# A change to a kernel

A Trainium2 kernel in Tile. Each change is traced through the code before it is run; then its result is given, and at the end why.

## The inputs

From the reference program:

~~~python
D_MODEL = 2048
BATCH = 1
SEQ = 256
DEPTH = 1
HEAD_DIM = 128
NSA_HEADS = 8
NSA_KV_HEADS = 2
NSA_GROUP = NSA_HEADS // NSA_KV_HEADS
CMP_BLOCK = 32
CMP_STRIDE = 16
CMP_HIDDEN = 256
SEL_BLOCK = 64
SEL_TOP = 8
WINDOW = 512
MLA_HEADS = 8
MLA_Q_RANK = 384
MLA_KV_RANK = 256
MLA_NOPE_DIM = 128
MLA_ROPE_DIM = 64
MLA_V_DIM = 128
ROPE_THETA = 10000.0
D_FF = 5632
Q_BLOCK = 128
EPS = 1e-6
NEG = -1e30
FORCE_SCORE = 1e4
NSA_WIDTH = NSA_HEADS * HEAD_DIM
MLA_WIDTH = MLA_HEADS * MLA_V_DIM
MIX_WIDTH = NSA_WIDTH + MLA_WIDTH
NSA_KV_WIDTH = NSA_KV_HEADS * HEAD_DIM
MLA_QK_DIM = MLA_NOPE_DIM + MLA_ROPE_DIM
IN_SPLITS = (NSA_WIDTH,) + (NSA_KV_WIDTH,) * 6 + (NSA_HEADS * 3, MLA_Q_RANK, MLA_KV_RANK, MLA_ROPE_DIM)
IN_DIM = sum(IN_SPLITS)
kernel_name = "hybrid_nsa_mla_macaron_layer"
~~~

The reference program's inputs, by name, type and shape:

~~~text
x: float32 [1, 256, 2048]
ffn1_norm: float32 [1, 2048]
ffn1_w_gate: float32 [1, 2048, 5632]
ffn1_w_up: float32 [1, 2048, 5632]
ffn1_w_down: float32 [1, 5632, 2048]
mix_norm: float32 [1, 2048]
w_in: float32 [1, 2048, 3288]
nsa_q_norm: float32 [1, 128]
nsa_k_norm: float32 [1, 3, 128]
nsa_cmp_pos_k: float32 [1, 32, 128]
nsa_cmp_w1_k: float32 [1, 4096, 256]
nsa_cmp_w2_k: float32 [1, 256, 128]
nsa_cmp_pos_v: float32 [1, 32, 128]
nsa_cmp_w1_v: float32 [1, 4096, 256]
nsa_cmp_w2_v: float32 [1, 256, 128]
mla_q_a_norm: float32 [1, 384]
mla_w_uq: float32 [1, 384, 1536]
mla_kv_a_norm: float32 [1, 256]
mla_w_ukv: float32 [1, 256, 2048]
mla_q_norm: float32 [1, 192]
mla_k_norm: float32 [1, 192]
out_norm_nsa: float32 [1, 1024]
out_norm_mla: float32 [1, 1024]
w_out: float32 [1, 2048, 2048]
ffn2_norm: float32 [1, 2048]
ffn2_w_gate: float32 [1, 2048, 5632]
ffn2_w_up: float32 [1, 2048, 5632]
ffn2_w_down: float32 [1, 5632, 2048]
~~~

## The kernel

This version passes the check below. Parts that the changes do not touch are left out, as marked.

~~~python
from contextlib import ExitStack
import numpy as np
import concourse.bass as bass
from concourse import mybir
F32 = mybir.dt.float32
F32R = mybir.dt.float32r
I32 = mybir.dt.int32
AF = mybir.ActivationFunctionType
ALU = mybir.AluOpType
PSUM = bass.MemoryType.PSUM
P = 128
T = 256
D = 2048
C = D // P
FF = 5632
NF = FF // P
CH = 11
NCH = NF // CH
EPS = 1e-6
BIG = -1e30
RAW, SPLIT, ACC = 4, 4, 4
NEVER = 1e9
G_FFN1, G_MIX, G_FFN2 = 0, 16, 32
G_ONSA, G_OMLA, G_CKV, G_CQ = 48, 56, 64, 66
G_NQ, G_NK, G_MQ, G_MK = 69, 70, 73, 74
NPAR = 75
def _layout(inp):
    f = {k: np.asarray(v)[0] for k, v in inp.items()}
    o = {}
    def cols(v, n):
        return v.reshape(n, P).T
    o["x"] = f["x"].T.reshape(C, P, T).transpose(1, 0, 2)
    o["par"] = np.concatenate(
        [cols(f["ffn1_norm"], 16), cols(f["mix_norm"], 16), cols(f["ffn2_norm"], 16),
         cols(f["out_norm_nsa"], 8), cols(f["out_norm_mla"], 8), cols(f["mla_kv_a_norm"], 2),
         cols(f["mla_q_a_norm"], 3), cols(f["nsa_q_norm"], 1), f["nsa_k_norm"].T,
         cols(f["mla_q_norm"][:P], 1), cols(f["mla_k_norm"][:P], 1)], axis=1)
    o["rgain"] = np.stack([np.broadcast_to(f[n][P:], (P, 64)) for n in ("mla_q_norm", "mla_k_norm")], axis=1)
    w = np.stack([f["ffn1_w_gate"][:, :2 * P], f["ffn1_w_up"][:, :2 * P]], axis=1)
    o["first"] = w.reshape(4, 4, P, 2, 2, P).transpose(0, 2, 1, 4, 3, 5).reshape(4, P, 4 * 4 * P)
    for n in ("ffn1", "ffn2"):
        for m in ("gate", "up"):
            w = f[f"{n}_w_{m}"]
            o[f"{n}_{m}"] = w.reshape(C, P, NF, P).transpose(2, 1, 0, 3).reshape(NF, P, C * P)
        w = f[f"{n}_w_down"]
        o[f"{n}_down"] = w.reshape(NCH, CH, P, C, P).transpose(0, 3, 2, 1, 4).reshape(NCH, C, P, CH * P)
    w = f["w_in"]
    def rows4(lo, hi):
        return w[:, lo:hi].reshape(4, 4, P, hi - lo).transpose(0, 2, 1, 3).reshape(4, P, 4 * (hi - lo))
    o["w_q"] = np.stack([rows4(0, 512), rows4(512, 1024)])
    o["w_cmp"] = w[:, 1024:1536].reshape(C, P, 4, P).transpose(2, 1, 0, 3).reshape(4, P, C * P)
    o["w_sel"] = rows4(1536, 2048)
    o["w_win"] = rows4(2048, 2560)
    o["w_gcq"] = rows4(2560, 2968)
    o["w_ckv"] = rows4(2968, 3288)
    for n in "kv":
        o[f"w1{n}"] = f[f"nsa_cmp_w1_{n}"].reshape(4, 8, P, 256).transpose(0, 2, 1, 3).reshape(4, P, 8 * 256)
        o[f"w2{n}"] = f[f"nsa_cmp_w2_{n}"].reshape(2, P, P).transpose(1, 0, 2)
    o["pos"] = np.stack([f["nsa_cmp_pos_k"].T, f["nsa_cmp_pos_v"].T], axis=1)
    o["w_uq"] = f["mla_w_uq"].reshape(3, P, 4, 384).transpose(2, 1, 0, 3).reshape(4, P, 3 * 384)
    o["w_ukv"] = f["mla_w_ukv"].reshape(2, P, 4, 512).transpose(2, 1, 0, 3).reshape(4, P, 2 * 512)
    o["w_out"] = f["w_out"].reshape(2, 8, P, 8, 256).transpose(0, 3, 2, 1, 4).reshape(2, 8, P, 8 * 256)
    o["ident"] = np.eye(P, dtype=np.float32)
    o["fold"] = np.concatenate([np.eye(64), np.eye(64)]).astype(np.float32)
    i = np.arange(P)[:, None]
    j = np.arange(T)[None, :]
    ok0, ok1 = j[:, :P] <= i, j <= i + P
    dist = np.concatenate([np.where(ok0, j[:, :P] - i, 0), np.where(ok1, j - i - P, 0)], axis=1)
    okay = np.concatenate([ok0, ok1], axis=1)
    slopes = 2.0 ** (-np.arange(1, 9, dtype=np.float32))
    o["mask"] = np.where(okay, 0.0, BIG).astype(np.float32)
    o["alibi"] = np.where(okay[None], slopes[:, None, None] * dist[None], BIG).astype(np.float32)
    n = np.arange(32)
    t = np.arange(T)
    okc = (n[None, :] < 15) & (n[None, :] * 16 + 31 <= t[:, None])
    bc = np.where(okc[:, None, :], -slopes[None, :, None] * (t[:, None] - (n * 16 + 15.5)[None, :])[:, None, :], BIG)
    o["alibi_c"] = bc.reshape(2, P, 2, 4, 32).transpose(1, 2, 0, 3, 4).astype(np.float32)
    o["okc"] = (t >= 31).reshape(2, P).T.astype(np.float32)
    inv = np.float32(10000.0) ** (-np.arange(32, dtype=np.float32) / np.float32(32))
    ang = t.astype(np.float32)[:, None] * inv[None, :]
    cs = np.stack([np.cos(ang), np.sin(ang)], axis=1).astype(np.float32)
    o["rot"] = np.concatenate([cs, cs], axis=2).reshape(2, P, 2, 64).transpose(1, 2, 0, 3)
    return {k: np.ascontiguousarray(v) for k, v in o.items()}
def _emit(tc, a, out, phases=("ffn1", "mix", "ffn2"), dbg=None):
    with ExitStack() as es:
        es.enter_context(tc.manual_schedule())
        _Layer(tc, a, out, es, phases, dbg).run()
class _Engine:
    def __init__(self, layer, eng, cost):
        self.layer, self.eng, self.cost, self.clk = layer, eng, cost, 0.0
    def __getattr__(self, name):
        f = getattr(self.eng, name)
        def call(*args, **kw):
            r = f(*args, **kw)
            aps = [x for x in args if isinstance(x, bass.AP)]
            ins = aps[1:] + [v for k, v in kw.items() if k not in ("out", "accum_out") and isinstance(v, bass.AP)]
            out = kw["out"] if "out" in kw else aps[0]
            n = 1
# ... lines 99 to 104 left out
            for x in ins:
                l.seen[x.tensor.name] = self.clk + 0.1
            if "accum_out" in kw:
                self.clk += 0.06
                l.wrote(kw["accum_out"], self.clk + 0.2)
            return r
        setattr(self, name, call)
        return call
class _Layer:
    def __init__(self, tc, a, out, es, phases, dbg):
        self.tc, self.nc, self.a, self.out, self.phases = tc, tc.nc, a, out, phases
        self.es = es
        self.cp = es.enter_context(tc.tile_pool(name="cp", bufs=1))
        self.wp = es.enter_context(tc.tile_pool(name="wp", bufs=1))
        self.sp = es.enter_context(tc.tile_pool(name="sp", bufs=1))
        self.ps = es.enter_context(tc.tile_pool(name="ps", bufs=1, space=PSUM))
        self.live, self.n_sq, self.dma, self.ev, self.side, self.times, self.seen, self.used = 0, 0, 0.0, {}, [], {}, {}, {}
        self.pe = _Engine(self, tc.nc.tensor, None)
        self.S = _Engine(self, tc.nc.scalar, lambda name, n: 0.07 + n * 0.000833)
        self.V = _Engine(self, tc.nc.vector, lambda name, n: 0.07 + n * 0.00104)
        self.G = _Engine(self, tc.nc.gpsimd, lambda name, n: 0.28 + n * 0.002)
    def span(self, ap):
        step, lo = ap.ap[0][0], ap.offset
        lo = lo % step if step else lo
        return lo, lo + sum(s * (n - 1) for s, n in ap.ap[1:]) + 1
    def wrote(self, ap, t):
        d = self.times.setdefault(ap.tensor.name, {})
        d[self.span(ap)] = t
    def when(self, ap):
        lo, hi = self.span(ap)
        return max((t for (a, b), t in self.times.get(ap.tensor.name, {}).items() if a < hi and lo < b), default=0.0)
    def mark(self, key, *aps):
        self.ev[key] = max([self.pe.clk] + [self.when(x) for x in aps])
    def at(self, *keys):
        return lambda: max(self.ev.get(k, NEVER) for k in keys)
    def fresh(self, *aps):
        return max(self.when(x) for x in aps)
    def room(self, n):
        return lambda: 0.0 if self.live + n <= ACC else NEVER
    def spawn(self, gen, last=False):
        self.side.insert(len(self.side) if last else 0, [0.0, gen])
    def weave(self, x, y, n=2):
        todo = [x, y]
        while todo:
            g = todo.pop(0)
            to = self.n_used + n
            while self.n_used < to:
                w = next(g, StopIteration)
                if w is StopIteration:
                    g = None
                    break
                yield w
            if g is not None:
                todo.append(g)
    def go(self, dense, until=None):
        dense, hold = list(dense), 0.0
        def due(w):
            return w() if callable(w) else w
        def step(gen):
            w = next(gen, StopIteration)
            return 0.0 if w is None else w
        while dense or (self.side if until is None else until not in self.ev):
            now = self.pe.clk
            while self.half and self.when(self.half[0][1]) <= now:
                self.finish()
            while self.arrived() <= now:
                self.ahead()
            for t in self.side:
                if due(t[0]) <= now:
                    t[0] = step(t[1])
                    if t[0] is StopIteration:
                        self.side.remove(t)
                    break
            else:
                if dense and due(hold) <= now:
                    hold = step(dense[0])
                    if hold is StopIteration:
                        dense.pop(0)
                        hold = 0.0
                else:
                    self.pe.clk = min([due(t[0]) for t in self.side] + ([due(hold)] if dense else [])
                                      + [self.when(x[1]) for x in self.half[:1]] + [self.arrived()])
                    assert self.pe.clk < NEVER, "nothing can go on"
    def bank(self, tag, bufs):
        t = self.ps.tile([P, 512], F32, name=f"ps_{tag}", tag=tag, bufs=bufs)
        self.used.setdefault(tag, []).append(t.tensor.name)
        return t
    def slot(self, tag="t", n=1, bufs=2):
        u = self.used.get(tag, [])[-bufs:]
        return max([self.seen.get(x, 0.0) for x in u[:max(0, len(u) + n - bufs)]], default=0.0)
    def acc(self):
        self.live += 1
        return self.bank("acc", ACC)
    def mm(self, out, l, r, start, stop):
        n = 1
        for s in r.shape[1:]:
            n *= s
        self.pe_time(n / 2400 if r.dtype == F32R else max(n, 64) / 600, l, r, out)
        self.nc.tensor.matmul(out, l, r, start=start, stop=stop)
    def pe_time(self, t, l, r, out):
        self.pe.clk = max(self.pe.clk, self.when(l), self.when(r)) + t + 0.0025
        self.wrote(out, self.pe.clk + 0.2)
    def turn(self, out, src, ident=None):
        self.pe_time(0.107, src, src, out)
        self.nc.tensor.transpose(out, src, self.ident if ident is None else ident)
    def mm3(self, out, L, R, start, stop):
        self.mm(out, L[0], R[0], start, False)
        self.mm(out, L[0], R[1], False, False)
        self.mm(out, L[1], R[0], False, stop)
    def mm2(self, out, L, R, start, stop):
        self.mm(out, L[0], R, start, False)
        self.mm(out[:, 0], L[1], R[:, 0], False, stop)
    def split(self, hi, lo, src, gain=None):
        nc = self.nc
        if gain is None:
            self.S.copy(hi, src)
            self.V.tensor_sub(lo, src, hi.bitcast(F32))
        else:
            self.S.activation(hi, src, AF.Copy, scale=gain)
            self.V.scalar_tensor_tensor(lo, src, gain, hi.bitcast(F32), op0=ALU.mult, op1=ALU.subtract)
    def rsqrt(self, y, v, tag, shape):
        V, G = self.V, self.G
        t = self.sp.tile(shape, F32, name="nw_t", tag=f"nw_{tag}")
        V.tensor_scalar(y.bitcast(I32), v.bitcast(I32), 1, None, op0=ALU.logical_shift_right)
        V.tensor_scalar(y.bitcast(I32), y.bitcast(I32), -1.0, float(0x5F3759DF), op0=ALU.mult, op1=ALU.add)
        G.tensor_scalar(v, v, -0.5, None, op0=ALU.mult)
        for _ in range(3):
            G.tensor_mul(t, y, y)
            G.tensor_mul(t, t, v)
            G.tensor_scalar(t, t, 1.5, None, op0=ALU.add)
            G.tensor_mul(y, y, t)
    def weights(self):
        a = self.a
        seq, self.pairs = [], set()
        H = C // 2 * P
        def ffn(n):
            for k in range(NCH):
                for i in range(CH):
                    if n == "ffn1" and k == 0 and i < 2:
                        seq.extend((a["first"][2 * i + q], [512, 512, 1024] if i + q == 0 else [1024, 1024])
                                   for q in range(2))
                        continue
                    for m in ("gate", "up"):
                        seq.append((a[f"{n}_{m}"][k * CH + i], [H, H]))
                self.pairs.add(len(seq))
                for d in range(C):
                    seq.append((a[f"{n}_down"][k, d], [6 * P, 5 * P]))
        def rows(x, w):
            for i in range(4):
                seq.append((x[i], [2 * w, 2 * w]))
        if "ffn1" in self.phases:
            ffn("ffn1")
        if "mix" in self.phases:
            rows(a["w_cmp"], 512)
            for x, y in (("w_sel", "w1k"), ("w_win", "w1v")):
                for i in range(4):
                    seq.append((a[x][i], [1024, 1024]))
                    seq.append((a[y][i], [1024, 1024]))
            rows(a["w_q"][0], 512)
            rows(a["w_gcq"], 408)
            rows(a["w_ckv"], 320)
            rows(a["w_q"][1], 512)
            for i in range(4):
                seq.append((a["w_uq"][i], [768, 384]))
                seq.append((a["w_ukv"][i], [1024]))
            for h in range(2):
                for i in range(8):
                    seq.append((a["w_out"][h, i], [1024, 1024]))
        if "ffn2" in self.phases:
            ffn("ffn2")
        self.seq = seq
        self.parts = [(r, sum(s[:i]), n, i + 1 == len(s)) for r, (_, s) in enumerate(seq) for i, n in enumerate(s)]
        at = 0
        while at < len(self.parts):
            if seq[self.parts[at][0]][1] == [6 * P, 5 * P] and self.parts[at][0] in self.pairs:
                p = self.parts[at:at + 6]
                self.parts[at:at + 6] = p[0::2] + p[1::2]
                at += 5
            at += 1
        self.raw, self.done, self.before, self.half = {}, {}, {}, []
        self.n_load = self.n_split = self.n_used = 0
    def fetch(self, out, src, free=0.0):
        self.nc.sync.dma_start(out, src)
        n = 1
        for x in out.shape:
            n *= x
        self.dma = max(self.dma, max(free, self.pe.clk) + 1.5) + n * 4 / 360e3
        self.wrote(out, self.dma + 0.1)
    def load(self, free=0.0):
        if self.n_load < len(self.seq):
            ap, s = self.seq[self.n_load]
            t = self.wp.tile([P, 2048], F32, name="raw", tag="raw", bufs=RAW)
            self.raw[self.n_load] = t
            if self.n_load:
                self.fetch(t[:, :sum(s)], ap, free)
            self.n_load += 1
    def arrived(self):
        if self.n_split >= min(self.n_used + SPLIT, len(self.parts)):
            return NEVER
        r, lo, n, _ = self.parts[self.n_split]
        return self.when(self.raw[r][:, lo:lo + n]) if r in self.raw else NEVER
    def ahead(self):
        r, lo, n, last = self.parts[self.n_split]
        if self.n_split in self.before:
            self.before.pop(self.n_split)()
        hi_t = self.wp.tile([P, 1024], F32R, name="w_hi", tag="w_hi", bufs=SPLIT)
        lo_t = self.wp.tile([P, 1024], F32R, name="w_lo", tag="w_lo", bufs=SPLIT)
        hi, lw, raw = hi_t[:, :n], lo_t[:, :n], self.raw[r][:, lo:lo + n]
        self.S.copy(hi, raw)
        self.done[self.n_split] = (hi, lw)
        self.half.append((self.n_split, hi, lw, raw, last))
        self.n_split += 1
    def finish(self):
        _, hi, lw, raw, last = self.half.pop(0)
        self.V.tensor_sub(lw, raw, hi.bitcast(F32))
        if last:
            self.load(self.V.clk)
    def take(self, inner):
        while self.n_split <= self.n_used:
            self.ahead()
        while self.half and self.half[0][0] <= self.n_used:
            self.finish()
        w = self.done.pop(self.n_used)
        self.n_used += 1
        return [t.rearrange("p (k n) -> p k n", n=inner) for t in w]
    def norm_chunk(self, h, c, gain, ssq):
        g, x = self.par[:, gain + c:gain + c + 1], self.xT[:, c]
        yield self.fresh(x)
        self.S.activation(h[:, c, 0], x, AF.Copy, scale=g)
        s = ssq
        if ssq is not None:
            if c:
                s = yield from self.scratch()
            self.S.activation(s, x, AF.Square)
            yield self.fresh(s)
        self.V.scalar_tensor_tensor(h[:, c, 1], x, g, h[:, c, 0].bitcast(F32), op0=ALU.mult, op1=ALU.subtract)
        if s is not ssq:
            self.V.tensor_add(ssq, ssq, s)
            self.n_sq -= 1
    def scratch(self):
        yield lambda: 0.0 if self.n_sq < 2 else NEVER
        self.n_sq += 1
        return self.sp.tile([P, T], F32, name="sq", tag="sq", bufs=2)
    def square(self, ssq, src, first):
        nc = self.nc
        if first:
            self.S.activation(ssq, src, AF.Square)
        else:
            s = self.sp.tile([P, T], F32, name="sq", tag="sq", bufs=2)
            self.S.activation(s, src, AF.Square)
            self.V.tensor_add(ssq, ssq, s)
    def spread(self, ssq, n, key):
        yield self.fresh(ssq)
        yield self.slot()
        p = self.bank("t", 2)
        for tb in range(2):
            self.mm(p[:, tb:tb + 1], ssq[:, tb * P:tb * P + P], self.ones, True, True)
        v = self.sp.tile([P, 2], F32, name="rc_v", tag="rc_v")
        self.V.tensor_scalar(v, p[:, 0:2], 1.0 / n, EPS, op0=ALU.mult, op1=ALU.add)
        self.rc = self.cp.tile([P, 2], F32, name="rc", tag="rc" + key)
        self.rsqrt(self.rc, v, "b", [P, 2])
        yield self.fresh(self.rc)
        yield self.slot()
        p = self.bank("t", 2)
        for tb in range(2):
            self.turn(p[:, tb * P:tb * P + P], self.rc[:, tb:tb + 1].to_broadcast([P, P]))
        r = self.cp.tile([P, T], F32, name="rb", tag="rbB" if key in ("m", "o1") else "rbA")
        self.S.copy(r, p[:, :T])
        self.rb = r
        self.mark("rb" + key)
    def new_h(self):
        return self.cp.tile([P, C, 2, T], F32R, name="h", tag="h")
    def new_ssq(self):
        return self.cp.tile([P, T], F32, name="ssq", tag="ssq")
    def ffn(self, h, ssq, after, first):
        nc = self.nc
        key = "f1" if first else "f2"
        def swish(ap, p, act, k, i):
            n = k * CH + i
            yield self.at("rb" + key, *([("act", key, n - 2)] if n > 1 else []))
            g, u, t, w = (ap.tile([P, T], F32, name=f"ff_{n}", tag=f"ff_{n}", bufs=2) for n in "gutw")
            self.S.copy(t, p[0][:, 1])
            self.S.copy(w, p[1][:, 1])
            yield self.fresh(t, w)
            self.V.tensor_add(g, p[0][:, 0], t)
            self.V.tensor_add(u, p[1][:, 0], w)
            if p[0].tensor.name not in extra:
                self.live -= 2
            self.V.tensor_mul(g, g, self.rb)
            self.V.tensor_mul(u, u, self.rb)
            self.S.activation(t, g, AF.Tanh, scale=0.5)
            yield self.fresh(t)
            self.V.scalar_tensor_tensor(g, t, 1.0, g, op0=ALU.add, op1=ALU.mult)
            self.V.tensor_mul(u, g, u)
            self.S.copy(act[:, i, 0], u)
            yield self.fresh(act[:, i, 0])
            self.V.tensor_sub(act[:, i, 1], u, act[:, i, 0].bitcast(F32))
            self.mark(("act", key, n))
        extra = set()
        def pair(spare=False):
            p = self.bank("s", 2) if spare else self.acc()
            if spare:
                extra.add(p.tensor.name)
            return p.rearrange("p (a t) -> p a t", a=2)
        def added(p, d, last):
            for b in range(2):
                self.V.scalar_tensor_tensor(self.xT[:, d], p[:, b], 0.25, self.xT[:, d], op0=ALU.mult, op1=ALU.add)
            self.live -= 1
            if last:
                yield from after(d)
            yield
        def squares():
            for c in range(C):
                yield self.fresh(self.xT[:, c])
                if c == 0:
                    self.G.tensor_mul(ssq, self.xT[:, c], self.xT[:, c])
                else:
                    s = self.sp.tile([P, T], F32, name="sq", tag="sq", bufs=2)
                    self.G.tensor_mul(s, self.xT[:, c], self.xT[:, c])
                    self.G.tensor_add(ssq, ssq, s)
            yield from self.spread(ssq, D, key)
        if first:
            self.spawn(squares())
        def dense(ap):
            for k in range(NCH):
                act = ap.tile([P, CH, 2, T], F32R, name="act", tag="act", bufs=2)
                for i in range(CH):
                    if first and k == 0 and i < 2:
                        if i == 1:
                            continue
                        p = [pair() for _ in range(4)]
                        c = 0
                        while c < C:
                            w = self.take(P)
                            for j in range(w[0].shape[1] // 4):
                                for b in range(4):
                                    self.mm2(p[b], [x[:, 4 * j + b] for x in w], h[:, c], c == 0, c == C - 1)
                                c += 1
                            if c == C:
                                for b in range(2):
                                    self.spawn(swish(ap, p[2 * b:2 * b + 2], act, k, b))
                            yield
                        continue
                    spare = first and k == 0 and i == 2
                    if not spare:
                        yield self.room(2)
                    p = [pair(spare) for _ in range(2)]
                    for m in range(2):
                        for half in range(2):
                            w = self.take(P)
                            for c in range(8):
                                cc = half * 8 + c
                                self.mm2(p[m], [x[:, c] for x in w], h[:, cc], cc == 0, cc == C - 1)
                            if not first and k + i + m + half == 0:
                                self.spawn(self.spread(ssq, D, key))
                            yield
                    self.spawn(swish(ap, p, act, k, i))
                acc = {}
                first3 = [(d, lo, n) for lo, n in ((0, 6), (6, 5)) for d in range(3)]
                for d, lo, n in first3 + [(d, lo, n) for d in range(3, C) for lo, n in ((0, 6), (6, 5))]:
                    if lo == 0:
                        yield self.room(1)
                        acc[d] = pair()
                    w = self.take(P)
                    for f in range(n):
                        if d == 0:
                            yield self.at(("act", key, k * CH + lo + f))
                        self.mm2(acc[d], [x[:, f] for x in w], act[:, lo + f], lo + f == 0, lo + f == CH - 1)
                    yield
                    if lo:
                        self.spawn(added(acc.pop(d), d, k == NCH - 1))
        with self.tc.tile_pool(name="act", bufs=1) as ap:
            self.go([dense(ap)])
    def mix(self, h, ssq, after):
        nc, sp, a = self.nc, self.sp, self.a
        V, S, G = self.V, self.S, self.G
        par = self.par
        mm, turn = self.mm, self.turn
        with self.tc.tile_pool(name="mx", bufs=1) as mx, ExitStack() as early, ExitStack() as lately:
            pool = [mx, early.enter_context(self.tc.tile_pool(name="ea", bufs=1))]
            def const(name, shape, where=0):
                t = pool[where].tile(shape, F32, name=name, tag=name)
                nc.sync.dma_start(t, a[name])
                return t
            def tile(shape, name, tag=None, bufs=1, dt=F32):
                return pool[0].tile(shape, dt, name=name, tag=tag or name, bufs=bufs)
            def brief(shape, name, tag=None, bufs=1, dt=F32):
                return pool[1].tile(shape, dt, name=name, tag=tag or name, bufs=bufs)
            def square_sum(out, src, n, scale=1.0):
                junk = sp.tile([P, 384], F32, name="junk", tag="junk")
                S.activation(junk[:, :n], src, AF.Square, scale=scale, accum_out=out)
            pos = const("pos", [P, 2, 32], 1)
            okc = const("okc", [P, 2])
            rot = const("rot", [P, 2, 2, 64])
            rgain = const("rgain", [P, 2, 64])
            fold = const("fold", [P, 64], 1)
            w2 = [const(f"w2{n}", [P, 2, P], 1) for n in "kv"]
            ct = brief([P, 4, T], "ct")
            nsa = tile([P, 16, T], "nsa")
            vv = nsa[:, 0:4].rearrange("p (a b) d -> p a b d", a=2)
# ... lines 505 to 516 left out
            def tokens(n, then):
                yield self.room(2)
                p = [self.acc(), self.acc()]
                for q in range(8):
# ... lines 521 to 527 left out
                    yield
                self.spawn(then(p))
            def cmp_in():
                for i in range(4):
                    yield self.room(1)
                    p = self.acc().rearrange("p (a t) -> p a t", a=2)
                    for half in range(2):
                        w = self.take(P)
                        for c in range(8):
                            cc = half * 8 + c
                            self.mm2(p, [x[:, c] for x in w], h[:, cc], cc == 0, cc == C - 1)
                        if i + half == 0:
                            self.spawn(self.spread(ssq, D, "m"))
                        yield
                    self.spawn(cmp_evict(i, p))
            def cmp_evict(i, p):
                yield self.at("rbm")
                t = yield from self.scratch()
                S.copy(t, p[:, 1])
                yield self.fresh(t)
                V.tensor_add(t, p[:, 0], t)
                self.live -= 1
                V.tensor_mul(ct[:, i], t, self.rb)
                self.n_sq -= 1
                if i % 2 == 1:
                    self.mark(f"ct{i // 2}")
            b = tile([P, 32, 2, 2, 32], "bsp", "mha", dt=F32R)
            blocks = b.rearrange("p j a g n -> p j (a g n)")
            G.memset(b.bitcast(F32), 0.0)
            def windows(kv):
                yield self.at(f"ct{kv}")
                f = brief([P, 2, 32, 15], "blk", bufs=2)
                for g in range(2):
                    row = ct[:, 2 * kv + g]
                    win = bass.AP(tensor=row.tensor, offset=row.offset, ap=[row.ap[0], [1, 32], [16, 15]])
                    V.tensor_add(f[:, g], win, pos[:, kv][:, :, None].to_broadcast([P, 32, 15]))
                if kv:
                    yield self.at("hk")
                for g in range(2):
                    S.copy(b[:, :, 0, g, :15], f[:, g])
                yield self.fresh(b[:, :, 0])
                for g in range(2):
                    V.tensor_sub(b[:, :, 1, g, :15], f[:, g], b[:, :, 0, g, :15].bitcast(F32))
                self.mark(f"blk{kv}", b)
            def hidden(kv):
                yield self.at(f"blk{kv}")
                yield self.room(1)
                p = self.acc()[:, :256]
# ... lines 576 to 583 left out
                S.copy(e, p)
                self.live -= 1
                if kv == 0:
                    self.mark("hk")
                self.spawn((finish_v if kv else finish_k)(e))
            def gelu(e):
                yield self.fresh(e)
# ... lines 591 to 600 left out
                yield self.fresh(y)
                S.activation(y, y, AF.Tanh, scale=float(np.sqrt(2.0 / np.pi)))
                yield self.fresh(y)
                V.scalar_tensor_tensor(y, y, 1.0, x, op0=ALU.add, op1=ALU.mult)
                yield self.fresh(y)
                return y
            def finish_k(e):
                hk = yield from gelu(e)
                yield self.slot()
                pk = self.bank("t", 2)[:64, :P]
# ... lines 611 to 616 left out
                junk = sp.tile([P, 384], F32, name="junk", tag="junk")
                S.activation(junk[:64, :P], kc[:64], AF.Square, accum_out=kcs[:64])
                yield self.fresh(kcs)
                V.tensor_scalar(kcs[:64], kcs[:64], 1.0 / P, EPS, op0=ALU.mult, op1=ALU.add)
# ... lines 621 to 629 left out
            def finish_v(e):
                hv = yield from gelu(e)
                hvr = brief([P, 2, 2, 4, 32], "hvr")
                V.tensor_copy(hvr, hv.rearrange("p b (g n) -> p b g n", g=2)[:, :, :, None, :].to_broadcast([P, 2, 2, 4, 32]))
                yield self.fresh(hvr)
                yield self.slot()
                pv = self.bank("t", 2)[:, :256].rearrange("p (g d) -> p g d", g=2)
                for g in range(2):
                    for b in range(2):
                        mm(pv[:, g], hvr[:, b, g].rearrange("p r n -> p (r n)"), w2[1][:, b], b == 0, b == 1)
                S.activation(vcR, pv, AF.Copy, scale=0.5)
                self.mark("vcR", vcR)
# ... lines 642 to 749 left out
            def up_q(i):
                yield self.at("cT", "late")
                yield self.room(2)
                p = yield from self.up(cT, 2, 3, 384)
                self.spawn(up_q_end(i, p))
            def up_k(i):
                yield self.room(2)
                p = yield from self.up(cT, 0, 2, 512)
                self.spawn(up_k_end(i, p))
            def arrays():
                if not mla:
                    m = self.cp.tile([P, 32, T], F32, name="mla", tag="h")
                    mla["v"] = m[:, 0:8].rearrange("p (a h) (b d) -> p a (h b) d", a=2, b=2)
                    mla["kT"], mla["qT"], mla["kr"], mla["qr"] = m[:, 8:16], m[:, 16:24], m[:, 24:28], m[:, 28:32]
            def up_turn(src, rope, i, dst, dst_r, g):
                pt = self.bank("t", 2).rearrange("p (h t) -> p h t", h=2)
                for j in range(2):
# ... lines 767 to 826 left out
            pool[1] = lately.enter_context(self.tc.tile_pool(name="la", bufs=1))
            self.mark("late")
            cn = brief([P, 2, 5, P], "cn")
            oss = [self.cp.tile([P, T], F32, name=f"oss{i}", tag=f"oss{i}") for i in range(2)]
            HALF = ((0, 128), (128, 256))
# ... lines 832 to 860 left out
            def soft(e, z, m, mode, lo, n, tb, s, bias):
                V.tensor_tensor_reduce(out=e[:, lo:lo + n], in0=s, in1=bias[:, lo:lo + n], scale=-1.0, scalar=3e38,
                                       op0=ALU.add, op1=ALU.min, accum_out=m[:, tb, mode:mode + 1])
                S.activation(e[:, lo:lo + n], e[:, lo:lo + n], AF.Exp, scale=-1.0, bias=m[:, tb, mode:mode + 1],
                             accum_out=z[:, tb, mode:mode + 1])
            def flip(e):
                yield self.slot()
                pt = self.bank("t", 2)[:, :384]
                for i in range(3):
                    turn(pt[:, i * P:i * P + P], e[:, i * P:i * P + P])
                w = brief([P, 384], "p_t", bufs=4)
                S.copy(w, pt)
                return w
            def weigh(po, w, v, first, last):
                mm(po, v(0), w[:, :T], first, False)
                mm(po[:, P:], v(1), w[:, T:], False, last)
            def gather(po, kb, gain, ss, first):
                mh = mhs[kb // 8][:, kb % 8]
                S.activation(mh[:, 0], po, AF.Copy, scale=par[:, gain:gain + 1])
                s = ss
                if not first:
                    s = sp.tile([P, T], F32, name="sq", tag="sq", bufs=2)
                S.activation(s, po, AF.Square)
                V.scalar_tensor_tensor(mh[:, 1], po, par[:, gain:gain + 1], mh[:, 0].bitcast(F32),
                                       op0=ALU.mult, op1=ALU.subtract)
                if not first:
                    V.tensor_add(ss, ss, s)
            biases = {}
            def bias(hd):
                if hd <= 8:
                    biases[hd] = t = brief([P, 384], "bias", bufs=2)
                    nc.sync.dma_start(t, a["alibi"][hd] if hd < 8 else a["mask"])
            def nsa_head(hd):
# ... lines 894 to 921 left out
                yield self.fresh(*w)
                yield self.at(f"pc{g}", "vcR")
                if mhs[0] is None:
                    mhs[0] = tile([P, 8, 2, T], "mha", dt=F32R)
                yield self.slot()
# ... lines 927 to 930 left out
                gather(po, hd, G_ONSA + hd, oss[0], hd == 0)
                self.mark(f"o{hd}", mhs[0][:, hd])
            def mla_head(hd):
                i, j = divmod(hd, 2)
                H = hd + 8
                yield self.at(f"qT{i}", f"kT{i}", f"s{H - 1}", f"f{H - 2}")
                vm, kTm, qTm, kTr, qTr = (mla[n] for n in ("v", "kT", "qT", "kr", "qr"))
                rows = slice(64 * j, 64 * j + 64)
# ... lines 939 to 947 left out
                for tb, (lo, n) in enumerate(HALF):
                    soft(e, z, m, 0, lo, n, tb, s[:, lo:lo + n], biases[8])
                self.mark(f"s{H}")
                yield self.fresh(z)
                V.reciprocal(z[:, :, 0], z[:, :, 0])
                for tb, (lo, n) in enumerate(HALF):
                    V.tensor_scalar(e[:, lo:lo + n], e[:, lo:lo + n], z[:, tb, 0:1], None, op0=ALU.mult)
                yield self.fresh(e)
                yield self.at(f"o{H - 2}")
                w = yield from flip(e)
                self.mark(f"f{H}")
                yield self.fresh(w)
                yield self.at("o7")
                if mhs[1] is None:
                    mhs[1] = tile([P, 8, 2, T], "mhb", "nsa", dt=F32R)
                yield self.slot()
                po = self.bank("t", 2)[:, :T]
                weigh(po, w, lambda tb: vm[:, tb, hd], True, True)
                gather(po, H, G_OMLA + hd, oss[1], hd == 0)
                self.mark(f"o{H}", mhs[1][:, hd])
            ro = [None, None]
            def out_norm(half):
                yield self.at(f"o{8 * half + 7}")
                yield from self.spread(oss[half], 1024, f"o{half}")
                ro[half] = self.rb
            def project(half):
                yield self.at(f"o{8 * half + 7}")
                for i in range(8):
                    yield self.room(2)
                    ps = [self.acc()[:, :T], self.acc()[:, :T]]
                    for q in range(2):
                        w = self.take(256)
                        for b in range(2):
                            for k in range(4):
                                mh = mhs[half][:, 4 * q + k]
                                self.mm3(ps[b], [x[:, k, b * P:b * P + P] for x in w],
                                         (mh[:, 0], mh[:, 1]), q + k == 0, q == 1 and k == 3)
                        yield
                    self.spawn(projected(half, i, ps))
            def projected(half, i, ps):
                yield self.at(f"rbo{half}")
                for b in range(2):
                    d = 2 * i + b
                    t = sp.tile([P, T], F32, name="y", tag="y", bufs=2)
                    V.tensor_mul(t, ps[b], ro[half])
                    self.live -= 1
                    V.tensor_add(self.xT[:, d], self.xT[:, d], t)
                    if half == 1:
                        yield from after(d)
            bias(0)
            for g in range(2):
                self.spawn(cmp_heads(g), True)
            for hd in range(8):
                self.spawn(nsa_head(hd), True)
            for hd in range(8):
                self.spawn(mla_head(hd), True)
            for half in range(2):
                self.spawn(out_norm(half), True)
            ups = []
            for i in range(4):
# ... lines 1008 to 1023 left out
    def rope(self, out, src, gain, rot, tile, heads):
        V = self.V
        sh = [P, 2, heads, 64]
        g = tile(sh, "ro_g")
        c = tile(sh, "ro_c")
        V.tensor_mul(g, src, gain[:, None, None, :].to_broadcast(sh))
        V.tensor_mul(c, g, rot[:, 0][:, :, None, :].to_broadcast(sh))
        V.tensor_mul(g, g, rot[:, 1][:, :, None, :].to_broadcast(sh))
        V.tensor_sub(out[:, :, :, :32], c[:, :, :, :32], g[:, :, :, 32:])
        V.tensor_add(out[:, :, :, 32:], c[:, :, :, 32:], g[:, :, :, :32])
    def run(self):
        nc, a = self.nc, self.a
        self.weights()
        self.xT = self.cp.tile([P, C, T], F32, name="xT")
        self.par = self.cp.tile([P, NPAR], F32, name="par")
        self.ident = self.cp.tile([P, P], F32, name="ident")
        self.ones = self.cp.tile([P, 1], F32, name="ones")
        self.V.memset(self.ones, 1.0)
        self.S.activation(self.ones, self.ones, AF.Copy)
        gains = {"ffn1": G_FFN1, "mix": G_MIX, "ffn2": G_FFN2}
        ph = list(self.phases)
        h, ssq = self.new_h(), self.new_ssq()
        self.fetch(self.par, a["par"])
        self.load()
        c = q = 0
        while c < C:
            n = 1 if c < 2 else 2
            self.fetch(self.xT[:, c:c + n], a["x"][:, c:c + n])
            lo, w = sum(self.seq[0][1][:q]), self.seq[0][1]
            if q < len(w):
                self.fetch(self.raw[0][:, lo:lo + w[q]], self.seq[0][0][:, lo:lo + w[q]])
            elif q % 2:
                self.load()
            def norm(c=c, n=n):
                for i in range(c, c + n):
                    for _ in self.norm_chunk(h, i, gains[ph[0]], None if ph[0] == "ffn1" else ssq):
                        pass
            if ph[0] == "ffn1":
                self.before[q] = norm
            else:
                norm()
            c += n
            q += 1
        while self.n_load < RAW:
            self.load()
        nc.sync.dma_start(self.ident, a["ident"])
        for n, name in enumerate(ph):
            nxt = {}
            def after(d, nxt=nxt, n=n):
                if n + 1 < len(ph):
                    if d == 0:
                        nxt["h"], nxt["ssq"] = self.new_h(), self.new_ssq()
                    yield from self.norm_chunk(nxt["h"], d, gains[ph[n + 1]], nxt["ssq"])
                elif d % 2 == 1:
                    nc.sync.dma_start(self.out[:, d - 1:d + 1], self.xT[:, d - 1:d + 1])
            if name == "mix":
                self.mix(h, ssq, after)
            else:
                self.ffn(h, ssq, after, name == "ffn1")
            if nxt:
                h, ssq = nxt["h"], nxt["ssq"]
def kernel(**inputs):
    import concourse.bacc as bacc
    import concourse.tile as tile
    from concourse.bass_utils import run_bass_kernel_spmd
    arrays = _layout(inputs)
    nc = bacc.Bacc("TRN2", target_bir_lowering=False, num_devices=1)
    aps = {k: nc.dram_tensor(f"in_{k}", v.shape, mybir.dt.from_np(v.dtype), kind="ExternalInput").ap()
           for k, v in arrays.items()}
    out = nc.dram_tensor("out_0_dram", (P, C, T), F32, kind="ExternalOutput").ap()
# ... lines 1094 to 1096 left out
    y = r.results[0]["out_0_dram"]
    return np.ascontiguousarray(y.transpose(1, 0, 2).reshape(D, T).T)[None]
~~~

## The check

Each version is built for the chip and then run in the instruction-level simulator with its race detector on. The run must end, and the outputs must be finite and agree with the reference within bounds. A version can fail by a data race, a semaphore race, a deadlock, NaN or inf, wrong values, a read of memory that it has not written, or a refusal by the build. The simulator fills memory that was never written with NaN and refuses most reads of bytes that still belong to an earlier tile. Tile gives a tile its slot at its first write; tiles of one tag take their slots in the order in which the code first writes them, while other ready work may be reordered; a deadlock over slots is found when the kernel is built. The race detector takes semaphore waits and drains, with what follows from them, as order. Queue order serves between TensorE's matmuls and transposes, except in the row-tile case below; on another engine it does not order a compute instruction's write after an earlier compute instruction's read, whatever the distance. It also counts as data races, when nothing orders them, two engines on one PSUM bank and 32-partition quadrant, reads included; two matmuls from different row tiles of one tiling mode into one bank and quadrant; and two Pool instructions in which different Q7 cores both read or both write the same 16 partitions, the cores being counted from each operand's start partition. A wait on an engine's compute instruction covers its earlier compute instructions. Most reads of SBUF or PSUM bytes last written under another tensor's name are refused, padding included.

## Change 1, to the kernel above

~~~diff
--- before.py
+++ after.py
@@ -36,9 +36,9 @@
          cols(f["mla_q_a_norm"], 3), cols(f["nsa_q_norm"], 1), f["nsa_k_norm"].T,
          cols(f["mla_q_norm"][:P], 1), cols(f["mla_k_norm"][:P], 1)], axis=1)
     o["rgain"] = np.stack([np.broadcast_to(f[n][P:], (P, 64)) for n in ("mla_q_norm", "mla_k_norm")], axis=1)
-    w = np.stack([f["ffn1_w_gate"][:, :2 * P], f["ffn1_w_up"][:, :2 * P]], axis=1)
-    o["first"] = w.reshape(4, 4, P, 2, 2, P).transpose(0, 2, 1, 4, 3, 5).reshape(4, P, 4 * 4 * P)
     for n in ("ffn1", "ffn2"):
+        w = np.stack([f[f"{n}_w_gate"][:, :2 * P], f[f"{n}_w_up"][:, :2 * P]], axis=1)
+        o[f"{n}_first"] = w.reshape(4, 4, P, 2, 2, P).transpose(0, 2, 1, 4, 3, 5).reshape(4, P, 4 * 4 * P)
         for m in ("gate", "up"):
             w = f[f"{n}_w_{m}"]
             o[f"{n}_{m}"] = w.reshape(C, P, NF, P).transpose(2, 1, 0, 3).reshape(NF, P, C * P)
@@ -240,8 +240,8 @@
         def ffn(n):
             for k in range(NCH):
                 for i in range(CH):
-                    if n == "ffn1" and k == 0 and i < 2:
-                        seq.extend((a["first"][2 * i + q], [512, 512, 1024] if i + q == 0 else [1024, 1024])
+                    if k == 0 and i < 2:
+                        seq.extend((a[f"{n}_first"][2 * i + q], [1024, 1024] if seq else [512, 512, 1024])
                                    for q in range(2))
                         continue
                     for m in ("gate", "up"):
@@ -331,28 +331,18 @@
         g, x = self.par[:, gain + c:gain + c + 1], self.xT[:, c]
         yield self.fresh(x)
         self.S.activation(h[:, c, 0], x, AF.Copy, scale=g)
-        s = ssq
         if ssq is not None:
-            if c:
-                s = yield from self.scratch()
-            self.S.activation(s, x, AF.Square)
-            yield self.fresh(s)
+            self.add_square(ssq, x, c == 0)
         self.V.scalar_tensor_tensor(h[:, c, 1], x, g, h[:, c, 0].bitcast(F32), op0=ALU.mult, op1=ALU.subtract)
-        if s is not ssq:
-            self.V.tensor_add(ssq, ssq, s)
-            self.n_sq -= 1
+    def add_square(self, ssq, x, first):
+        s = ssq if first else self.sp.tile([P, T], F32, name="sqp", tag="sqp")
+        self.G.tensor_mul(s, x, x)
+        if not first:
+            self.G.tensor_add(ssq, ssq, s)
     def scratch(self):
         yield lambda: 0.0 if self.n_sq < 2 else NEVER
         self.n_sq += 1
         return self.sp.tile([P, T], F32, name="sq", tag="sq", bufs=2)
-    def square(self, ssq, src, first):
-        nc = self.nc
-        if first:
-            self.S.activation(ssq, src, AF.Square)
-        else:
-            s = self.sp.tile([P, T], F32, name="sq", tag="sq", bufs=2)
-            self.S.activation(s, src, AF.Square)
-            self.V.tensor_add(ssq, ssq, s)
     def spread(self, ssq, n, key):
         yield self.fresh(ssq)
         yield self.slot()
@@ -416,12 +406,7 @@
         def squares():
             for c in range(C):
                 yield self.fresh(self.xT[:, c])
-                if c == 0:
-                    self.G.tensor_mul(ssq, self.xT[:, c], self.xT[:, c])
-                else:
-                    s = self.sp.tile([P, T], F32, name="sq", tag="sq", bufs=2)
-                    self.G.tensor_mul(s, self.xT[:, c], self.xT[:, c])
-                    self.G.tensor_add(ssq, ssq, s)
+                self.add_square(ssq, self.xT[:, c], c == 0)
             yield from self.spread(ssq, D, key)
         if first:
             self.spawn(squares())
@@ -429,7 +414,7 @@
             for k in range(NCH):
                 act = ap.tile([P, CH, 2, T], F32R, name="act", tag="act", bufs=2)
                 for i in range(CH):
-                    if first and k == 0 and i < 2:
+                    if k == 0 and i < 2:
                         if i == 1:
                             continue
                         p = [pair() for _ in range(4)]
@@ -441,11 +426,13 @@
                                     self.mm2(p[b], [x[:, 4 * j + b] for x in w], h[:, c], c == 0, c == C - 1)
                                 c += 1
                             if c == C:
+                                if not first:
+                                    self.spawn(self.spread(ssq, D, key))
                                 for b in range(2):
                                     self.spawn(swish(ap, p[2 * b:2 * b + 2], act, k, b))
                             yield
                         continue
-                    spare = first and k == 0 and i == 2
+                    spare = k == 0 and i == 2
                     if not spare:
                         yield self.room(2)
                     p = [pair(spare) for _ in range(2)]
@@ -455,8 +442,6 @@
                             for c in range(8):
                                 cc = half * 8 + c
                                 self.mm2(p[m], [x[:, c] for x in w], h[:, cc], cc == 0, cc == C - 1)
-                            if not first and k + i + m + half == 0:
-                                self.spawn(self.spread(ssq, D, key))
                             yield
                     self.spawn(swish(ap, p, act, k, i))
                 acc = {}
@@ -988,7 +973,7 @@
                 yield self.at(f"rbo{half}")
                 for b in range(2):
                     d = 2 * i + b
-                    t = sp.tile([P, T], F32, name="y", tag="y", bufs=2)
+                    t = sp.tile([P, T], F32, name="y", tag="sq", bufs=2)
                     V.tensor_mul(t, ps[b], ro[half])
                     self.live -= 1
                     V.tensor_add(self.xT[:, d], self.xT[:, d], t)
~~~

### Trace

1. Hunks in order.
- `_layout`: `o["first"]` becomes `o["ffn1_first"]` and `o["ffn2_first"]`, each (4, 128, 2048).
- `weights`: both FFNs emit four `_first` rows; the piece list depends on `if seq`.
- `norm_chunk`: the square moves to `add_square` on Pool, with a new tag `sqp` in `sp`; `scratch` is no longer called there, and `square` goes.
- `squares`: uses `add_square`.
- `dense`: the four-accumulator opening now runs in ffn2 too, `spread` is spawned at its end, and `spare` banks of tag `s` are used in ffn2.
- `projected`: tile `y` moves from tag `y` to tag `sq`, bufs 2.

2. Layout. Columns 0..255 of gate and up are stacked to (2048, 2, 256) and reshaped (4,4,128,2,2,128), then transposed to (row group, partition, c, tile, matrix, 128). Block `4*j + b` has b = 2*tile + matrix. `p[2*b:2*b+2]` therefore gives gate then up of one tile, for ffn2 as for ffn1. Every key of `arrays` becomes a DRAM input, so `a["ffn2_first"]` exists. The tile indices match.

3. Can `if seq` choose wrongly inside the generator given to `extend`? Item 0 of ffn1 is evaluated with `seq` empty and yields [512,512,1024]. `extend` appends each generated item before requesting the next, so item 1 sees one entry and yields [1024,1024]. For ffn2 `seq` is long and all four rows are [1024,1024]. That gives 8 parts; each `take(P)` has shape[1] = 8, two values of c, so c runs 0,2,...,14 and reaches 16 on the eighth part. In ffn1 the parts give 1+1+2+6*2 = 16. The consumption agrees with the sequence.

4. PSUM at the ffn2 opening. Does `p = [pair() for _ in range(4)]` lack room? `mix` ends through `go`, whose loop runs until `self.side` is empty, and every accumulator holder lowers `live`. If the counts balance, `live` is 0 and the four pairs make it 4, equal to `ACC`. The mix body is partly left out, but `room` relies on the same balance. Tags acc 4, t 2 and s 2 make 8 banks. Block i=2 takes the two `s` banks, no longer used after the heads. Block i=3 asks `room(2)`, and that needs a swish.

5. Can the swish run? It needs `rbf2`. `spread(ssq, D, key)` is spawned before both swishes at c == C, and it uses only `t` banks, which nobody holds across the opening. It then marks `rbf2`; swish 0 and 1 each lower `live` by 2; swish 2 has its bank name in `extra` and lowers nothing. `spare` covers only i == 2. No cycle arises.

6. Is `ssq` complete when that spread starts? All `after` generators were drained by the mix `go`, so all sixteen chunks were added. For the mix phase they were drained by the ffn1 `go`. The removed line for `k + i + m + half == 0` could not fire for i = 0 any more, and its replacement takes its place.

7. `add_square` on Pool. x is in SBUF, `ssq` and `sqp` are SBUF float32, and no PSUM operand appears; the Trainium skill's GPSIMD page rules out only PSUM here. Both instructions start at partition 0 over 128 partitions, so each Pool core reads what it wrote. `sqp` has one slot: the multiply of chunk c+1 follows the add of chunk c, and both are emitted with no yield between. The slot is released by an earlier instruction, and Tile places the waits, including write after read.

8. Tag `sq` now holds `y`. Could a scratch holder keep both slots while `projected` writes t? `cmp_evict` takes scratch and gives it back early in mix, before any output norm. `gather` takes and finishes a `sq` tile without yielding. `norm_chunk` no longer holds one. In `projected` the multiply and add stand together before `yield from after(d)`. So no holder straddles. Space: `y` freed 2 KiB per partition and `sqp` takes 1 KiB, a net fall.

9. Order of chunk 0 against chunk 1. Old code emitted the square, yielded `fresh(s)`, then added; new code adds to `ssq` in the same step. If chunk 1's generator ran before chunk 0's, `ssq` would be read before its first write. `spawn` inserts at the front, so newer work is scanned first. Is both-due possible in ffn1's last chunk? Added(0) steps after part (1,5). Its Vector work is a 640-column split, 0.736, then two 256-column operations at 0.336 each, then 0.2: x0 is due near +1.61. The next dense part takes 5 * 0.325 = 1.625, so x0 is due when added(1) has just made its own first step, and x1 is not due then. The margin is thin.

10. If the clock also adds 0.2 between the two dependent operations, x0 slips to about +1.81, and after the 1.95 part x1 (about 1.94 on the same basis) may be due as well, and would go first. That rule sits in the omitted lines of `call` (99 to 104), so the order is not settled by the printed code. In mix, `projected(1, 0)` handles d = 0 and 1 in sequence, and the next generator comes about 5 µs later, so no inversion shows there.

11. Other names. `square` has no printed caller; `square_sum` is separate. Callers in omitted lines cannot be checked. `norm_chunk` remains a generator through its first yield, and the initial `norm` loop still drains it.

12. Weighing. The weight sequence, banks, slots and space all close. The riskiest new access is `self.G.tensor_add(ssq, ssq, s)` for chunk 1, which is safe when chunk 0's `G.tensor_mul` is emitted first; the printed costs place it first by a small margin. The failure there would be a read of unwritten `ssq`. The forecast is a pass, with that ordering as the main reservation.

Verdict before the run: it passes the check (chance of passing: 74 in 100).

### Result

The version read memory that it had not written, or went out of bounds.

~~~text
RuntimeError: Attempt to read data for sbuf tensor ssq_6443 (id: 920) accessed memory that's potentially conflicting with
  - ssq_76 (line 368, 
~~~

## Trying a fix

Step 9 names it: chunk 1's `G.tensor_add(ssq, ssq, s)` came before chunk 0's `G.tensor_mul`. The unwritten `ssq_6443` (id 920) is mix's sum; line 368 belongs to the old owner, `ssq_76`, and there the message is cut. First use must follow emission order, not `c`.

~~~diff
--- before.py
+++ after.py
@@ -115,4 +115,5 @@
         self.tc, self.nc, self.a, self.out, self.phases = tc, tc.nc, a, out, phases
         self.es = es
+        self.begun = set()
         self.cp = es.enter_context(tc.tile_pool(name="cp", bufs=1))
         self.wp = es.enter_context(tc.tile_pool(name="wp", bufs=1))
@@ -333,7 +334,9 @@
         self.S.activation(h[:, c, 0], x, AF.Copy, scale=g)
         if ssq is not None:
-            self.add_square(ssq, x, c == 0)
+            self.add_square(ssq, x)
         self.V.scalar_tensor_tensor(h[:, c, 1], x, g, h[:, c, 0].bitcast(F32), op0=ALU.mult, op1=ALU.subtract)
-    def add_square(self, ssq, x, first):
+    def add_square(self, ssq, x):
+        first = ssq.tensor.name not in self.begun
+        self.begun.add(ssq.tensor.name)
         s = ssq if first else self.sp.tile([P, T], F32, name="sqp", tag="sqp")
         self.G.tensor_mul(s, x, x)
@@ -407,5 +410,5 @@
             for c in range(C):
                 yield self.fresh(self.xT[:, c])
-                self.add_square(ssq, self.xT[:, c], c == 0)
+                self.add_square(ssq, self.xT[:, c])
             yield from self.spread(ssq, D, key)
         if first:
~~~

Whichever chunk is emitted first now writes `ssq`, and the fifteen others add to it, so no order of generators reads it unwritten. All are drained before `spread`. No tile or byte is added. The set rests on tensor names being distinct, as `ssq_76` and `ssq_6443` are. What remains is a fault hidden later, in the four-accumulator opening of ffn2 or in tag `sq` shared with `y`; both counts close in the printed code. Chance of passing: 87 in 100.

The patched version read memory that it had not written, or went out of bounds.

~~~text
RuntimeError: Attempt to read data for sbuf tensor ct_7019 (id: 1011) accessed memory that's potentially conflicting with
  - ff_t_6240 (line 378, 
~~~

### A second try, on top of the first

The first fault is gone: `ssq` is no longer named and the run reached mix. Now `ct_7019` (id 1011) is read where `ff_t_6240` last wrote; line 378 is the latter's, and there the message is cut. The printed reader of `ct` is `windows`. `cmp_evict(i, p)` marks `ct{i // 2}` when `i` is odd, without asking for the even half. The change put the squares on Pool ahead of `rsqrt`, so `rbm` likely comes later, and the second eviction is spawned before it. `spawn` puts that one in front: `cmp_evict(1)` takes scratch and marks `ct0` before `cmp_evict(0)` writes `ct[:, 0]`. Halves 2 and 3 have the same slip. Each eviction has to wait for the one before; chaining them keeps `ct0` and `ct1` true for any left-out reader.

~~~diff
--- before.py
+++ after.py
@@ -530,5 +530,5 @@
                     self.spawn(cmp_evict(i, p))
             def cmp_evict(i, p):
-                yield self.at("rbm")
+                yield self.at("rbm", *([("ct", i - 1)] if i else []))
                 t = yield from self.scratch()
                 S.copy(t, p[:, 1])
@@ -538,4 +538,5 @@
                 V.tensor_mul(ct[:, i], t, self.rb)
                 self.n_sq -= 1
+                self.mark(("ct", i))
                 if i % 2 == 1:
                     self.mark(f"ct{i // 2}")
~~~

`ct0` can now be marked only after `ct[:, 0]` and `ct[:, 1]` are written, and `ct1` after all four. The chain starts at `cmp_evict(0)`, which needs only `rbm` and scratch, so it cannot close on itself; at most four accumulators wait, and eviction 0 frees the first. No tile is added. The reservation is another order that rested on an early `rbm` in the left-out lines, or a fault in the new opening of ffn2. Chance of passing: 80 in 100.

The patched version passed the check.

The first patch ran without the second and removed the refusal on `ssq`; the second ran only on top of the first, and with both the check passes. The patched version was not run on a chip. The late `rbm` is an inference from the costs. The patch cures the fault, with more order than its readers need. The try says that each eviction has to wait for the one before, but the printed readers need only that each mark follow both of its rows: `cmp_evict(2)` now waits for `cmp_evict(1)`, though `windows(1)` needs rows 2 and 3. It gives up that freedom of emission and keeps the squares on Pool and the new ffn2 opening.

## Why change 1 failed

The deciding rule comes from the check: most reads of bytes that still belong to an earlier tile are refused. Before the change, `yield self.fresh(s)` between square and add left a gap in which a due chunk 0 could write `ssq`.

The second fault, in `ct`, falls under the same rule. An event says only what was emitted before its `mark`, so a mark made by the odd half vouches for both rows only if the even half was emitted earlier. Nothing printed forced that before the change either: the version passed because its order of events happened to suit.

A chip would be harmed by the first fault: by the emitted program, chunk 1 adds to old contents, then chunk 0's `tensor_mul` overwrites the sum and loses chunk 1's square. No chip run was made.

The trace in hindsight. Steps 9 and 10 reached the real mechanism, and step 12 then forecast a pass because "the printed costs place it first by a small margin". That treats an estimated clock as an ordering guarantee. No event, `at` or tile access forced chunk 0's write before chunk 1's add.

The 1.61 also assumed one 640-column split ahead of the two adds. The neighbouring pieces of 6 * 128 = 768 columns cost 0.869, giving 0.869 + 0.672 + 0.2 = 1.74, beyond the 1.625 of five `mm2` calls. Which split stood there is not pinned by the message, but the printed sizes already showed that the margin could turn. Step 9 had also noted that the old `yield` between square and add was removed, without asking what that pause protected.

The counts in steps 3, 4, 7 and 8 hold. Step 8 looked at `cmp_evict` for its scratch slots alone, and step 10 looked for inversions in mix at `projected` alone. Neither asked whether two evictions that wait for `rbm` could change places, which was the second fault. Step 10 also judged `projected` by the 5 µs between generators, without asking whether two of them could wait together for `rbo1`. The patched version depends on neither of the two orders of due times that failed. It still needs `after(0)` to start before any other `after`, since only `d == 0` makes `nxt["h"]` and `nxt["ssq"]`.

To carry over. When a change merges a square and its accumulation into one step of a generator scheduler that scans newer work first, check that the initialising write is tied to whichever chunk is emitted first, rather than to index 0 and estimated times. When a change moves the time of an event, check that each mark which stands for several writers waits for all of them.
